# A change to a kernel

A Trainium2 kernel in Tile for eight cores. Each change is traced through the code before it is run; then its result is given, and at the end why.

## The inputs

From the reference program:

~~~python
D_MODEL = 2048
BATCH = 1
SEQ = 256
DEPTH = 1
ATTN_WIDTH = D_MODEL // 2
CONV_WIDTH = D_MODEL - ATTN_WIDTH
HEAD_DIM = 128
N_HEADS = ATTN_WIDTH // HEAD_DIM
IN_COLS = 3 * ATTN_WIDTH + 2 * CONV_WIDTH
BLOCK = 256
TOP_BLOCKS = 3
Q_CHUNK = 16
CONV_K = 31
N_BUCKETS = 32
MAX_DISTANCE = 128
N_GROUPS = 4
EXPERTS_PER_GROUP = 8
N_EXPERTS = N_GROUPS * EXPERTS_PER_GROUP
EXPERT_TOP_K = 2
D_EXPERT = 256
PLE_DIM = 256
ALPHA = (2 * DEPTH) ** 0.25
BETA = (8 * DEPTH) ** -0.25
LN_EPS = 1e-5
kernel_name = "hymba_moba_conformer_hmoe_deepnorm"
_drawn_inputs = setup_float32
def setup_float32(seed: int = 0) -> dict:
    key = jax.random.key(0)
    ks = jax.random.split(key, 24)
    f32 = jnp.float32
    nrm = lambda k, shape, s: jax.random.normal(k, shape, f32) * s
    return {
        "x": nrm(ks[0], (BATCH, SEQ, D_MODEL), 1.0),
        "p": nrm(ks[1], (DEPTH, BATCH, SEQ, PLE_DIM), 1.0),
        "w_in": nrm(ks[2], (DEPTH, D_MODEL, IN_COLS), D_MODEL ** -0.5),
        "conv_w": nrm(ks[3], (DEPTH, CONV_K, CONV_WIDTH), CONV_K ** -0.5),
        "conv_b": nrm(ks[4], (DEPTH, CONV_WIDTH), 0.02),
        "conv_ln_g": 1.0 + nrm(ks[5], (DEPTH, CONV_WIDTH), 0.02),
        "conv_ln_b": nrm(ks[6], (DEPTH, CONV_WIDTH), 0.02),
        "w_out": nrm(ks[7], (DEPTH, ATTN_WIDTH + CONV_WIDTH, D_MODEL), BETA * D_MODEL ** -0.5),
        "rel_bias": nrm(ks[8], (N_BUCKETS, N_HEADS), 0.5),
        "ln1_g": 1.0 + nrm(ks[9], (DEPTH, D_MODEL), 0.02),
        "ln1_b": nrm(ks[10], (DEPTH, D_MODEL), 0.02),
        "router_g_w": nrm(ks[11], (DEPTH, D_MODEL, N_GROUPS), D_MODEL ** -0.5),
        "router_g_b": nrm(ks[12], (DEPTH, N_GROUPS), 0.01),
        "router_e_w": nrm(ks[13], (DEPTH, D_MODEL, N_EXPERTS), D_MODEL ** -0.5),
        "router_e_b": nrm(ks[14], (DEPTH, N_EXPERTS), 0.01),
        "expert_w_gu": nrm(ks[15], (DEPTH, N_EXPERTS, D_MODEL, 2 * D_EXPERT), D_MODEL ** -0.5),
        "expert_w_down": nrm(ks[16], (DEPTH, N_EXPERTS, D_EXPERT, D_MODEL), BETA * D_EXPERT ** -0.5),
        "ln2_g": 1.0 + nrm(ks[17], (DEPTH, D_MODEL), 0.02),
        "ln2_b": nrm(ks[18], (DEPTH, D_MODEL), 0.02),
        "ple_w": nrm(ks[19], (DEPTH, PLE_DIM, D_MODEL), 0.5 * PLE_DIM ** -0.5),
        "ple_gate_w": nrm(ks[20], (DEPTH, D_MODEL, D_MODEL), D_MODEL ** -0.5),
    }
def setup_float32(seed=0):
    import zlib
    import numpy as np
    out = dict(_drawn_inputs(seed))
    spreads = {}
    factors = {'conv_b': 3.532,
     'conv_ln_g': 6.003,
     'conv_ln_b': 5.896,
     'router_g_b': 6.491,
     'router_e_b': 5.383,
     'ln2_g': 2.909,
     'ln2_b': 2.928}
    for name, (base, spread) in spreads.items():
        noise = np.random.default_rng([zlib.crc32(name.encode()), seed]).standard_normal(out[name].shape)
        drawn = base * np.exp(spread * noise) if base else spread * noise
        out[name] = __import__('jax').numpy.asarray(drawn.astype(out[name].dtype))
    for name, factor in factors.items():
        out[name] = (out[name] * factor).astype(out[name].dtype)
    return out
def setup_inputs():
    return {k: jnp.asarray(v).astype(jnp.bfloat16) for k, v in setup_float32(0).items()}
~~~

## The kernel

This version passes the check below. Parts that the changes do not touch are left out, as marked.

~~~python
import math
import numpy as np
from concourse import mybir
import concourse.bass as bass
from concourse.libnrt import logical_to_physical_core_id, CoreAddress
from concourse.replica_groups import get_dma_mask_from_physical
BF = mybir.dt.bfloat16
F32 = mybir.dt.float32
I32 = mybir.dt.int32
ALU = mybir.AluOpType
ACT = mybir.ActivationFunctionType
AX = mybir.AxisListType.X
MESH = ("core_a", "core_b", "hbm")
GROUPS = [list(range(8))]
ALPHA = 2.0 ** 0.25
EPS = 1e-5
NEG = -1e30
CAP = 64
def input_shard_spec():
    return {
        "conv_w": (None, None, MESH),
        "conv_b": (None, MESH),
        "conv_ln_g": (None, MESH),
        "conv_ln_b": (None, MESH),
        "rel_bias": (None, MESH),
        "expert_w_gu": (None, MESH, None, None),
        "expert_w_down": (None, MESH, None, None),
        "ple_w": (None, None, MESH),
        "ple_gate_w": (None, None, MESH),
    }
def _route(arm, rank):
    base = arm.logical - arm.logical % 8
    me = logical_to_physical_core_id(base + arm.logical % 8, arm.node_id_4)
    to = logical_to_physical_core_id(base + rank, arm.node_id_4)
    peer = CoreAddress.from_physical(to)
    return dict(pid=peer.pnc, routing_id=peer.rid, dma_engine_mask=get_dma_mask_from_physical(me, to))
def _engines_in(arm, rank):
    base = arm.logical - arm.logical % 8
    to = logical_to_physical_core_id(base + rank, arm.node_id_4)
    return sum(get_dma_mask_from_physical(logical_to_physical_core_id(base + r, arm.node_id_4), to).bit_count() for r in range(8) if r != rank)
def _bucket_onehot():
    n_b, max_d = 32, 128
    x = np.arange(384)
# ... lines 44 to 57 left out
def kernel(tc, ins, outs):
    nc = tc.nc
    V, S, T, G = nc.vector, nc.scalar, nc.tensor, nc.gpsimd
    onehot_dram = nc.inline_tensor(_bucket_onehot(), name="bucket_onehot")
    sync_dep = mybir.DependencyInfo(mybir.DependencyClass.Sync, mybir.DependencyReason.DATA)
    def send(cc, k, out, in_, **pattern):
        inc = cc.remote_dma_broadcast_einops(out, in_, remote_sem=cc.sems[k], **pattern)
        cc.wait_inc(cc.sems[k], inc, acquire=[out])
# ... lines 66 to 75 left out
    ):
# ... lines 77 to 80 left out
        def rstd_of(sums, nm, m=1.0, r=None):
            mean = ap.tile([128, 2], F32, name=nm + "_m")
            V.tensor_scalar(mean[:], sums[:, 0:2], 1.0 / m, None, op0=ALU.mult)
            v = ap.tile([128, 2], F32, name=nm + "_v")
            V.tensor_scalar(v[:], sums[:, 2:4], 1.0 / m, EPS, op0=ALU.mult, op1=ALU.add)
            for i in range(2):
                V.scalar_tensor_tensor(v[:, i:i + 1], mean[:, i:i + 1], mean[:, i:i + 1], v[:, i:i + 1], op0=ALU.mult, op1=ALU.subtract)
            last = V.tensor_scalar(v[:], v[:], -1.0, EPS, op0=ALU.mult, op1=ALU.max)
            r = ap.tile([128, 2], F32, name=nm + "_r") if r is None else r
            G.tensor_tensor(r[:, 0:2], v[:], nhalf[:], op=ALU.pow)
            mean_last.append(last)
            return mean, r
        wsrc = cp.tile([128, 128], BF, name="wsrc")
        V.memset(wsrc[:], 0.0)
        wps_ = pwm.tile([128, 512], F32, name="wm")
        def keep_clock(n, after=None, w=512):
            if after is None:
                for _ in range(n):
                    T.matmul(wps_[:, 0:w], wsrc[:], wsrc[:].unsqueeze(1).broadcast_to([128, w // 128, 128]), start=True, stop=True)
            else:
                with tc.issue_after(after.ins):
                    for _ in range(n):
                        T.matmul(wps_[:, 0:w], wsrc[:], wsrc[:].unsqueeze(1).broadcast_to([128, w // 128, 128]), start=True, stop=True)
        keep_clock(9)
        warm_act = cp.tile([1, 1], F32, name="warm_act")
        V.memset(warm_act[:], 0.0)
        S.activation(warm_act[:], warm_act[:], ACT.Tanh)
        diag = bp.tile([128, 31, 128], BF, name="diag", tag="big")
        xx = bp.tile([128, 2, 2048], BF, name="xx", tag="big")
        x = xx[:, 0, :].rearrange("p (i f) -> p i f", i=2)
        xT = xx[:, 1, :].rearrange("p (k t) -> p k t", k=8)
        paced = []
        def stream(out, in_, depth=4):
            d = nc.sync.dma_start(out=out, in_=in_)
            if len(paced) >= depth:
                tc.add_manual_dep(d.ins, paced[-depth].ins.name, sync_dep, reason="pace the weight stream")
            paced.append(d)
            return d
        def after(d, op):
            tc.add_manual_dep(d.ins, op.ins.name, sync_dep, reason="the exchange goes first")
        later = []
        cwt = cp.tile([31, 128], BF, name="cwt")
        S.dma_start(out=cwt[:], in_=ins["conv_w"][0])
        gu0 = wp.tile([128, 16, 512], BF, name="wgu0", tag="wgu0")
        S.dma_start(out=gu0[:, 0:2, :], in_=ins["expert_w_gu"][0, 0].rearrange("(k p) c -> p k c", p=128)[:, 0:2, :])
        relb = cp.tile([33, 1], BF, name="relb")
        V.memset(relb[:], NEG)
        S.dma_start(out=relb[0:32, :], in_=ins["rel_bias"][:, :])
        oh_f = tp_.tile([33, 384], F32, name="oh_f", tag="t2k")
        S.dma_start(out=oh_f[:], in_=onehot_dram[:])
        cbr = cp.tile([1, 128], BF, name="cbr")
        S.dma_start(out=cbr[:], in_=ins["conv_b"][:, :])
        for i in range(2):
            nc.sync.dma_start(out=x[:, i, :], in_=ins["x"][0, i * 128:(i + 1) * 128, bass.ds((pid & 1) * 1024, 1024)])
        wi = wp.tile([128, 5, 8, 256], BF, name="wi", tag="wdn")
        for j in (4, 3, 0, 1, 2):
            src = ins["w_in"][0, bass.ds((pid & 1) * 1024, 1024), bass.ds((pid & 6) * 128 + j * 1024, 256)].rearrange("(k p) c -> p k c", p=128)
            for kh in range(2):
                stream(wi[:, j, kh * 4:kh * 4 + 4], src[:, kh * 4:kh * 4 + 4])
        wo = wp.tile([128, 2, 2048], BF, name="wo", tag="wo")
        for r in (0, 1):
            for hh in range(2):
                d = stream(wo[:, r, hh * 1024:(hh + 1) * 1024], ins["w_out"][0, bass.ds(pid * 128 + r * 1024, 128), hh * 1024:(hh + 1) * 1024])
                if r == 0 and hh == 0:
                    wo_first = d
        cgb = cp.tile([128, 2, 128], BF, name="cgb")
        later.append(nc.sync.dma_start(out=cgb[:, 0, :], in_=ins["conv_ln_g"][0].partition_broadcast(128)))
        later.append(nc.sync.dma_start(out=cgb[:, 1, :], in_=ins["conv_ln_b"][0].partition_broadcast(128)))
        xown = ap.tile([128, 2, 256], BF, name="xown", tag="xown")
        for i in range(2):
            later.append(nc.sync.dma_start(
                out=xown[:, i, :],
                in_=ins["x"][0, bass.ds(pid * 16 + i * 128, 16), :].rearrange("a (q n) -> q a n", q=8),
            ))
        lnp = {}
        def load_ln(nm):
            t = cp.tile([128, 256], BF, name=nm + "_t")
            src = ins[nm][0]
            later.append(nc.sync.dma_start(out=t[:], in_=bass.AP(tensor=src.tensor, offset=src.offset, ap=[[256, 8], [0, 16], [1, 256]])))
            lnp[nm] = t
        load_ln("ln1_g")
        load_ln("ln1_b")
        wrg = cp.tile([128, 8, 8], BF, name="wrg")
        later.append(nc.sync.dma_start(out=wrg[:], in_=ins["router_g_w"][0].rearrange("(q f h) e -> f q (h e)", q=8, h=2)))
        wre = cp.tile([128, 8, 64], BF, name="wre")
        later.append(nc.sync.dma_start(out=wre[:], in_=ins["router_e_w"][0].rearrange("(q f h) e -> f q (h e)", q=8, h=2)))
        rb = cp.tile([32, 36], BF, name="rb")
        later.append(nc.sync.dma_start(out=rb[:, 0:4], in_=ins["router_g_b"][0].partition_broadcast(32)))
        later.append(nc.sync.dma_start(out=rb[:, 4:36], in_=ins["router_e_b"][0].partition_broadcast(32)))
        load_ln("ln2_g")
        load_ln("ln2_b")
        wple = wp.tile([128, 2, 256], BF, name="wple")
        later.append(nc.sync.dma_start(out=wple[:], in_=ins["ple_w"][0].rearrange("(k p) c -> p k c", p=128)))
        pt_in = ap.tile([128, 2, 256], BF, name="pt_in")
        later.append(nc.sync.dma_start(out=pt_in[:], in_=ins["p"][0, 0].rearrange("(i p) f -> p i f", p=128)))
        gst = ap.tile([32, 128], BF, name="gst")
        later.append(nc.sync.dma_start(out=gst[0:16, :], in_=ins["ln2_g"][0].rearrange("(k p) -> k p", p=128)))
        later.append(nc.sync.dma_start(out=gst[16:32, :], in_=ins["ln2_b"][0].rearrange("(k p) -> k p", p=128)))
        wgu = []
        def load_gu(j):
            g = gu0 if j == 0 else wp.tile([128, 16, 512], BF, name=f"wgu{j}", tag=f"wgu{j}")
            src = ins["expert_w_gu"][0, j].rearrange("(k p) c -> p k c", p=128)
            for k in range(1 if j == 0 else 0, 8):
                stream(g[:, k * 2:(k + 1) * 2, :], src[:, k * 2:(k + 1) * 2, :])
            wgu.append(g)
        for j in range(3):
            load_gu(j)
        idb = cp.tile([128, 128], BF, name="idb")
        G.memset(idb[:], 1.0)
        G.affine_select(out=idb[:], in_=idb[:], pattern=[[-1, 128]], compare_op=ALU.is_equal, fill=0.0, base=0, channel_multiplier=1)
        flip = cp.tile([128, 128], BF, name="flip")
        G.memset(flip[:], 1.0)
        G.affine_select(out=flip[:], in_=flip[:], pattern=[[1, 128]], compare_op=ALU.is_equal, fill=0.0, base=-127, channel_multiplier=1)
        upper = cp.tile([128, 128], BF, name="upper")
        G.memset(upper[:], 1.0)
        G.affine_select(out=upper[:], in_=upper[:], pattern=[[1, 128]], compare_op=ALU.is_gt, fill=0.0, base=0, channel_multiplier=-1)
        ones_b = cp.tile([128, 128], BF, name="ones_b")
        G.memset(ones_b[:], 1.0)
        sel = cp.tile([128, 2, 32], BF, name="sel")
        G.memset(sel[:], 0.0)
        ft = cp.tile([16, 8, 16], BF, name="ft")
        G.memset(ft[:], 1.0)
        G.affine_select(out=ft[:], in_=ft[:], pattern=[[0, 8], [1, 16]], compare_op=ALU.is_equal, fill=0.0, base=0, channel_multiplier=-1)
        nhalf = cp.tile([128, 2], F32, name="nhalf")
        G.memset(nhalf[:], -0.5)
        idf = cp.tile([128, 128], F32, name="idf")
        G.tensor_copy(idf[:], idb[:])
        iota_i = cp.tile([128, CAP], I32, name="iota_i")
        G.iota(iota_i[:], pattern=[[1, CAP]], base=1, channel_multiplier=0)
        iota_f = cp.tile([128, CAP], F32, name="iota_f")
        G.tensor_copy(iota_f[:], iota_i[:])
        oh_b = cp.tile([33, 384], BF, name="oh_b")
        G.tensor_copy(oh_b[:], oh_f[:])
        tps = [ptp.tile([128, 4, 256], BF, name="tp") for c in range(2)]
# ... lines 215 to 221 left out
        cps = ptp.tile([128, 128], BF, name="tp")
        T.transpose(cps[:, 0:31], cwt[:], idb[0:31, 0:31])
        cparh = cp.tile([128, 31], F32, name="cparh")
        V.tensor_scalar(cparh[:], cps[:, 0:31], 0.5, None, op0=ALU.mult)
        bps_ = psm.tile([128, 512], F32, name="sm")
        T.matmul(bps_[:, 0:128], ft[:].rearrange("p q a -> p (q a)"), ft[:].rearrange("p q a -> p (q a)"), start=True, stop=True)
        blk = cp.tile([128, 128], F32, name="blk")
# ... lines 229 to 231 left out
        bps = psm.tile([128, 512], F32, name="sm")
        T.matmul(bps[0:1, 0:384], relb[:], oh_b[:], start=True, stop=True)
        rv = cp.tile([1, 384], BF, name="rv")
        S.copy(rv[:], bps[0:1, 0:384])
        hank = cp.tile([128, 256], BF, name="hank")
        rva = rv[:]
        G.dma_start(out=hank[:], in_=bass.AP(tensor=rva.tensor, offset=rva.offset, ap=[list(rva.ap[0]), [1, 128], [1, 256]]))
        st_r = ap.tile([128, 8, 4], F32, name="st_r")
        cw = ap.tile([128, 2, 4], F32, name="cw")
        most8 = ap.tile([1, 8], F32, name="most8")
        pr_s = bp.tile([128, 5, 256], F32, name="pr_s", tag="big")
        pr_r = bp.tile([128, 5, 256], F32, name="pr_r", tag="big")
        mixr = bp.tile([128, 2, 8, 256], BF, name="mixr", tag="big")
        H = bp.tile([128, 8, 2, 256], BF, name="H", tag="big")
        with tc.collective(replica_groups=GROUPS, shared_outs=[pr_r[:], st_r[:], mixr[:], H[:], cw[:], most8[:]], sems=9) as ca:
            def project(j):
                ps = psm.tile([128, 512], F32, name="sm") if j == 2 else pmm.tile([128, 512], F32, name="mm")
                for b in range(2):
                    for k in range(8):
                        if j == 2:
                            T.matmul(ps[:, b * 256:(b + 1) * 256], xT[:, k, b * 128:(b + 1) * 128], wi[:, j, k, :], start=k == 0, stop=k == 7)
                        else:
                            T.matmul(ps[:, b * 256:(b + 1) * 256], wi[:, j, k, b * 128:(b + 1) * 128], xT[:, k, :], start=k == 0, stop=k == 7)
                return ps
            def block(ps, j, side):
                if j == 2:
                    return ps[:].rearrange("p (i c) -> p i c", i=2)[:, :, bass.ds(side * 128, 128)]
                return ps[:, bass.ds(side * 256, 256)]
            def view(t, j):
                return t[:, j, :].rearrange("p (i c) -> p i c", i=2) if j == 2 else t[:, j, :]
            def exchange(k, lo, hi):
                for arm in tc.SwitchCoreId([mybir.EngineType.Pool], n=128):
                    route = _route(arm, (arm.logical % 8) ^ 1)
                    assert route["dma_engine_mask"].bit_count() == 16
                    ca.remote_dma(pr_r[:, lo:hi], pr_s[:, lo:hi], remote_sem=ca.sems[k], **route)
                ca.wait_inc(ca.sems[k], 16, acquire=[pr_r[:, lo:hi]])
# ... lines 268 to 279 left out
            kps = project(1)
            S.copy(view(pr_s, 1), block(kps, 1, 1 - half_s))
            exchange(6, 0, 2)
            th = tp_.tile([128, 256], F32, name="th", tag="t1k")
            V.tensor_tensor(th[:], block(gps, 4, half_v), view(pr_r, 4), op=ALU.add)
            S.activation(th[:], th[:], ACT.Tanh, scale=0.5)
            at_ = tp_.tile([128, 256], F32, name="at_", tag="t1k")
            V.tensor_tensor(at_[:], block(aps, 3, half_v), view(pr_r, 3), op=ALU.add)
            upad = ap.tile([128, 288], BF, name="upad")
            V.memset(upad[:, 0:30], 0.0)
            V.scalar_tensor_tensor(upad[:, 30:286], th[:], 1.0, at_[:], op0=ALU.add, op1=ALU.mult)
            cgh = cp.tile([128, 2, 128], F32, name="cgh")
            G.tensor_scalar(cgh[:, 0, :], cgb[:, 0, :], 0.5, None, op0=ALU.mult)
            G.tensor_scalar(cgh[:, 1, :], cgb[:, 1, :], 0.5, None, op0=ALU.mult)
            yps = pmm.tile([128, 512], F32, name="mm")
            for i in range(2):
                for k in range(31):
                    T.matmul(yps[:, i * 128:(i + 1) * 128], upad[:, k + i * 128:k + i * 128 + 128], diag[:, k, :], start=k == 0, stop=False)
                last_mm = T.matmul(yps[:, i * 128:(i + 1) * 128], ones_b[0:1, :], cbr[:], start=False, stop=True)
            st_s = ap.tile([128, 4], F32, name="st_s")
            ysq = tp_.tile([128, 256], F32, name="ysq", tag="t1k")
            for i in range(2):
                V.tensor_reduce(st_s[:, i:i + 1], yps[:, i * 128:(i + 1) * 128], axis=AX, op=ALU.add)
                sq_op = S.activation(ysq[:, i * 128:(i + 1) * 128], yps[:, i * 128:(i + 1) * 128], ACT.Square, accum_out=st_s[:, 2 + i:3 + i])
            send(ca, 0, st_r[:], st_s[:], repeat="R p f -> S p R f")
            qT = ap.tile([128, 256], BF, name="qT")
            V.scalar_tensor_tensor(qT[:], block(qps, 0, half_v), scale_q, view(pr_r, 0), op0=ALU.mult, op1=ALU.add)
            kT = ap.tile([128, 256], BF, name="kT")
            k_op = V.tensor_tensor(kT[:], block(kps, 1, half_v), view(pr_r, 1), op=ALU.add)
            probs = ap.tile([128, 2, 256], BF, name="probs", tag="probs")
            for i in range(2):
                w = 128 * (i + 1)
                sp = pmm.tile([128, 512], F32, name="mm")
                T.matmul(sp[:, 0:w], qT[:, i * 128:(i + 1) * 128], kT[:, 0:w], start=True, stop=False)
                qk_mm = T.matmul(sp[:, 0:w], flip[:], hank[:, 128 * (1 - i):128 * (1 - i) + w], start=False, stop=True)
                with tc.issue_after(sq_op.ins):
                    mx = ap.tile([128, 1], F32, name=f"mx{i}")
                    V.tensor_reduce(mx[:], sp[:, 0:w], axis=AX, op=ALU.max, negate=True)
                    pe = tp_.tile([128, 256], F32, name=f"pe{i}", tag="t1k")
                    sm = ap.tile([128, 1], F32, name=f"smx{i}")
                    S.activation(pe[:, 0:w], sp[:, 0:w], ACT.Exp, bias=mx[:], accum_out=sm[:])
                    rs = ap.tile([128, 1], F32, name=f"rs{i}")
                    V.reciprocal(rs[:], sm[:])
                    V.tensor_scalar(probs[:, i, 0:w], pe[:, 0:w], rs[:], None, op0=ALU.mult)
            with tc.issue_after(qk_mm.ins):
                vps = project(2)
            v_op = S.copy(view(pr_s, 2), block(vps, 2, 1 - half_s))
            after(paced[14], k_op)
            after(paced[15], sq_op)
            for d in paced[16:20]:
                after(d, v_op)
            exchange(8, 2, 3)
            cst = ap.tile([128, 4], F32, name="cst")
            V.tensor_reduce(cst[:], st_r[:].rearrange("p r f -> p f r"), axis=AX, op=ALU.add)
            cmu, crs = rstd_of(cst, "cv", 1024.0)
            ptt = ptp.tile([128, 3, 128], BF, name="tp")
            for n, (i, jt) in enumerate(((0, 0), (1, 0), (1, 1))):
                ptt_tp = T.transpose(ptt[:, n, :], probs[:, i, jt * 128:(jt + 1) * 128], idb[:])
            keep_clock(6, ptt_tp, 256)
            yc = tp_.tile([128, 256], F32, name="yc", tag="t1k")
            yt = tp_.tile([128, 256], F32, name="yt", tag="t1k")
            ysl = ap.tile([128, 2, 128], BF, name="ysl")
            for i in range(2):
                V.scalar_tensor_tensor(yc[:, i * 128:(i + 1) * 128], yps[:, i * 128:(i + 1) * 128], cmu[:, i:i + 1], cgh[:, 0, :], op0=ALU.subtract, op1=ALU.mult)
            for i in range(2):
                yc_op = V.scalar_tensor_tensor(yc[:, i * 128:(i + 1) * 128], yc[:, i * 128:(i + 1) * 128], crs[:, i:i + 1], cgh[:, 1, :], op0=ALU.mult, op1=ALU.add)
            S.activation(yt[:], yc[:], ACT.Tanh)
            vt = ap.tile([128, 2, 128], BF, name="vt")
            with tc.issue_after(yc_op.ins):
              V.tensor_tensor(vt[:], block(vps, 2, half_v), view(pr_r, 2), op=ALU.add)
            pTt = ap.tile([128, 3, 128], BF, name="pTt")
            with tc.issue_after(yc_op.ins):
                V.tensor_copy(pTt[:], ptt[:])
            ops_ = pmm.tile([128, 512], F32, name="mm")
            T.matmul(ops_[:, 0:128], vt[:, 0, :], pTt[:, 0, :], start=True, stop=True)
            T.matmul(ops_[:, 128:256], vt[:, 0, :], pTt[:, 1, :], start=True, stop=False)
            pv_mm = T.matmul(ops_[:, 128:256], vt[:, 1, :], pTt[:, 2, :], start=False, stop=True)
            catT = ap.tile([128, 2, 256], BF, name="catT", tag="catT")
            cat_op = S.copy(catT[:, 0, :], ops_[:, 0:256])
            V.scalar_tensor_tensor(ysl[:].rearrange("p i c -> p (i c)"), yt[:], 1.0, yc[:], op0=ALU.add, op1=ALU.mult)
            ytp = ptp.tile([128, 256], BF, name="tp")
            for i in range(2):
                T.transpose(ytp[:, i * 128:(i + 1) * 128], ysl[:, i, :], idb[:])
            V.tensor_copy(catT[:, 1, :], ytp[:])
            mixs = bp.tile([128, 8, 2, 256], BF, name="mixs", tag="big")
            of = bp.tile([128, 2, 8, 256], BF, name="of", tag="big")
            n_ev = 0
            for i in range(2):
                for nb in range(4):
                    ps = pmm.tile([128, 512], F32, name="mm")
                    for r in range(2):
                        mix_mm = T.matmul(ps[:], catT[:, r, i * 128:(i + 1) * 128], wo[:, r, nb * 512:(nb + 1) * 512], start=r == 0, stop=r == 1)
                    mix_cp = (V.tensor_copy if n_ev % 2 == 0 else S.copy)(mixs[:, nb * 2:nb * 2 + 2, i, :], ps[:].rearrange("p (q n) -> p q n", q=2))
                    if n_ev == 6:
                        with tc.issue_after(mix_cp.ins):
                            V.memset(of[:], 0.0)
                    if n_ev == 7:
                        for d in paced[24:28]:
                            after(d, mix_cp)
                    n_ev += 1
                send(ca, 1 if i == 0 else 7, mixr[:, i], mixs[:, :, i, :], rearrange="R (S a) q f -> S (R a) q f", sizes={"a": 16, "q": 8})
            keep_clock(22, pv_mm, 256)
            load_gu(3)
            wdn = wp.tile([128, 8, 2048], BF, name="wdn", tag="wdn")
            srd = ins["expert_w_down"][0].rearrange("j (k p) c -> p (j k) c", p=128)
            for nb in range(4):
                for jp in range(4):
                    stream(wdn[:, jp * 2:jp * 2 + 2, nb * 512:(nb + 1) * 512], srd[:, jp * 2:jp * 2 + 2, nb * 512:(nb + 1) * 512])
            wg = wp.tile([128, 16, 256], BF, name="wg", tag="wo")
            srg = ins["ple_gate_w"][0].rearrange("(k p) c -> p k c", p=128)
            for k in range(4):
                stream(wg[:, k * 4:(k + 1) * 4, :], srg[:, k * 4:(k + 1) * 4, :])
            def stats_of(pss, mm, resid, nm):
                st = ap.tile([128, 4], F32, name=nm + "st")
                z = tp_.tile([128, 2, 256], F32, name=nm + "z", tag="t2k")
                sq = tp_.tile([128, 2, 256], F32, name=nm + "sq", tag="t2k")
                for i in range(2):
                    V.scalar_tensor_tensor(z[:, i, :], resid[:, i, :], ALPHA, pss[i][:, 0:256], op0=ALU.mult, op1=ALU.add, accum_out=st[:, i:i + 1])
                    S.activation(sq[:, i, :], z[:, i, :], ACT.Square, accum_out=st[:, 2 + i:3 + i])
                sps = psm.tile([128, 512], F32, name="sm")
                smm = T.matmul(sps[:, 0:4], blk[:], st[:], start=True, stop=True)
# ... lines 401 to 404 left out
            h = ap.tile([128, 2, 256], F32, name="h")
            hb = ap.tile([128, 2, 256], BF, name="hb")
            pss = []
            for i in range(2):
                ps = pmm.tile([128, 512], F32, name="mm")
# ... lines 410 to 414 left out
            pT = ap.tile([128, 2, 256], BF, name="pT")
            pps = ptp.tile([128, 2, 256], BF, name="tp")
            for i in range(2):
                for k in range(2):
                  with tc.issue_after(l1_mm.ins):
                    T.transpose(pps[:, k, i * 128:(i + 1) * 128], pt_in[:, i, k * 128:(k + 1) * 128], idb[:])
            S.copy(pT[:], pps[:])
            pwp = psm.tile([128, 512], F32, name="sm")
            for i in range(2):
                for k in range(2):
                  with tc.issue_after(l1_mm.ins):
                    T.matmul(pwp[:, i * 256:(i + 1) * 256], pT[:, k, i * 128:(i + 1) * 128], wple[:, k, :], start=k == 0, stop=k == 1)
            pw = ap.tile([128, 2, 256], F32, name="pw")
            S.activation(pw[:].rearrange("p i n -> p (i n)"), pwp[:], ACT.Copy, scale=0.5)
            zg = tp_.tile([128, 2, 256], F32, name="zg", tag="t2k")
            for i in range(2):
                zg_op = G.tensor_tensor(zg[:, i, :], z1[:, i, :], lnp["ln1_g"][:], op=ALU.mult)
            mu1, r1 = rstd_of(ms1, "l1")
            nmu = ap.tile([128, 2], F32, name="nmu")
            V.tensor_scalar(nmu[:], mu1[:], -1.0, None, op0=ALU.mult)
            for i in range(2):
              with tc.issue_after(mean_last[-1].ins):
                V.scalar_tensor_tensor(zg[:, i, :], lnp["ln1_g"][:], nmu[:, i:i + 1], zg[:, i, :], op0=ALU.mult, op1=ALU.add)
            hsum = ap.tile([128, 2], F32, name="hsum")
            for i in range(2):
                V.scalar_tensor_tensor(h[:, i, :], zg[:, i, :], r1[:, i:i + 1], lnp["ln1_b"][:], op0=ALU.mult, op1=ALU.add, accum_out=hsum[:, i:i + 1])
            for i in range(2):
                hb_op = S.copy(hb[:, i, :], h[:, i, :])
            after(paced[31], hb_op)
            send(ca, 2, H[:].rearrange("p q i n -> p q (i n)"), hb[:].rearrange("p i n -> p (i n)"), repeat="R (q a) f -> S (R a) q f", sizes={"a": 16, "q": 8})
            wrb = cp.tile([128, 16, 36], F32, name="wrb")
            with tc.issue_after(zg_op.ins):
                G.tensor_copy(wrb[:, :, 0:4], wrg[:].rearrange("p q (h e) -> p (q h) e", h=2))
                G.tensor_copy(wrb[:, :, 4:36], wre[:].rearrange("p q (h e) -> p (q h) e", h=2))
            hps = ptp.tile([128, 512], F32, name="tp")
# ... lines 450 to 453 left out
            hT = tp_.tile([128, 2, 8, 2, 16], F32, name="hT", tag="t2k")
            for hf in range(2):
                (V.tensor_copy if hf == 0 else S.copy)(hT[:, hf].rearrange("p q i a -> p i q a"), hps[:, hf * 256:(hf + 1) * 256].rearrange("p (i q a) -> p i q a", i=2, q=8))
            lps = psm.tile([128, 512], F32, name="sm")
# ... lines 458 to 464 left out
            lg = ap.tile([32, 36], F32, name="lg")
            V.tensor_tensor(lg[:], lps[0:32, 0:36], rb[:], op=ALU.add)
            ngm = ap.tile([32, 1], F32, name="ngm")
            V.tensor_reduce(ngm[:], lg[:, 0:4], axis=AX, op=ALU.max, negate=True)
            eg = ap.tile([32, 4], F32, name="eg")
            sg = ap.tile([32, 1], F32, name="sg")
            S.activation(eg[:], lg[:, 0:4], ACT.Exp, bias=ngm[:], accum_out=sg[:])
            gneg = ap.tile([32, 4], F32, name="gneg")
            V.tensor_scalar(gneg[:], lg[:, 0:4], ngm[:], -NEG, op0=ALU.add, op1=ALU.mult)
            le = ap.tile([32, 4, 8], F32, name="le")
            V.tensor_tensor(le[:], lg[:, 4:36].rearrange("p (g e) -> p g e", g=4), gneg[:].unsqueeze(2).broadcast_to([32, 4, 8]), op=ALU.add)
            le2 = le[:].rearrange("p g e -> p (g e)")
            t8 = ap.tile([32, 8], F32, name="t8")
            V.max(t8[:], le2)
            ee = ap.tile([32, 1], F32, name="ee")
            S.activation(ee[:], t8[:, 0:1], ACT.Exp, scale=-1.0, bias=t8[:, 1:2])
            m1 = ap.tile([32, 32], F32, name="m1")
            V.tensor_scalar(m1[:], le2, t8[:, 0:1], None, op0=ALU.is_equal)
            m2 = ap.tile([32, 32], F32, name="m2")
            V.tensor_scalar(m2[:], le2, t8[:, 1:2], None, op0=ALU.is_equal)
            den = ap.tile([32, 1], F32, name="den")
            V.scalar_tensor_tensor(den[:], ee[:], 1.0, sg[:], op0=ALU.add, op1=ALU.mult)
            V.reciprocal(den[:], den[:])
            top = V.scalar_tensor_tensor(m1[:], m2[:], ee[:], m1[:], op0=ALU.mult, op1=ALU.add)
            for d in paced[32:36]:
                after(d, top)
            c1 = ap.tile([32, 32], F32, name="c1")
            V.tensor_scalar(c1[:], m1[:], den[:], None, op0=ALU.mult)
            send(ca, 3, cw[:], c1[:], rearrange="R (i a) (S j) -> S (R a) i j", sizes={"i": 2, "a": 16, "j": 4})
            msk = ap.tile([128, 2, 4], BF, name="msk")
            V.tensor_scalar(msk[:], cw[:], 0.0, None, op0=ALU.is_gt)
            cps2 = psm.tile([128, 512], F32, name="sm")
            T.matmul(cps2[:, 0:4], upper[:], msk[:, 0, :], start=True, stop=True)
            T.matmul(cps2[:, 4:8], upper[:], msk[:, 1, :], start=True, stop=False)
            T.matmul(cps2[:, 4:8], ones_b[:], msk[:, 0, :], start=False, stop=True)
            T.matmul(cps2[:, 8:12], ones_b[:], msk[:, 0, :], start=True, stop=False)
            cps_mm = T.matmul(cps2[:, 8:12], ones_b[:], msk[:, 1, :], start=False, stop=True)
            pos = ap.tile([128, 8], F32, name="pos")
            V.scalar_tensor_tensor(pos[:], cps2[:, 0:8], 1.0, msk[:].rearrange("p i j -> p (i j)"), op0=ALU.add, op1=ALU.mult)
            most = ap.tile([1, 1], F32, name="most")
# ... lines 505 to 507 left out
        P = ap.tile([128, 8, CAP], BF, name="P")
        xg = bp.tile([128, 16, 256], BF, name="xg", tag="big")
        yb = bp.tile([128, 2, 4, 512], BF, name="yb", tag="big")
        fs = bp.tile([128, 8, 2, 256], BF, name="fs", tag="big")
        PT = ap.tile([128, 4, 128], BF, name="PT")
        aths = [ap.tile([128, 2, CAP], F32, name=f"ath{j}") for j in range(4)]
        avs = [ap.tile([128, 2, CAP], F32, name=f"av{j}") for j in range(4)]
        acts = [ap.tile([128, 2, CAP], BF, name=f"at{j}") for j in range(4)]
        def Pi(t, i, st):
            return t[:, i * 4 + st * 2:i * 4 + st * 2 + 2, :].rearrange("p j s -> p (j s)")
        def Pall(t, i):
            return t[:, i * 4:(i + 1) * 4, :].rearrange("p j s -> p (j s)")
        gcol = cp.tile([128, 16], F32, name="gcol")
        gcb = cp.tile([128, 32], BF, name="gcb")
        def gate_up(PT, acts, fill):
            for i in range(2):
                V.tensor_tensor(P[:, i * 4:i * 4 + 4], pos[:, i * 4:i * 4 + 4].unsqueeze(2).broadcast_to([128, 4, CAP]), iota_f[:].unsqueeze(1).broadcast_to([128, 4, CAP]), op=ALU.is_equal)
            PW = ap.tile([128, 8, CAP], BF, name="PW", tag="PW")
            G.tensor_tensor(PW[:], P[:], cw[:].rearrange("p i j -> p (i j)").unsqueeze(2).broadcast_to([128, 8, CAP]), op=ALU.mult)
            for kb in range(8):
                ps = pmm.tile([128, 512], F32, name="mm")
# ... lines 529 to 533 left out
            for j in range(4):
                gp = pmm.tile([128, 4, CAP], F32, name="mm")
# ... lines 536 to 547 left out
                if j == 1:
                    tps = ptp.tile([128, 4, 128], BF, name="tp")
# ... lines 550 to 554 left out
                if j == 1 and fill:
                    gtp = ptp.tile([128, 32], BF, name="tp")
# ... lines 557 to 560 left out
                    hsp = psm.tile([128, 512], F32, name="sm")
# ... lines 562 to 566 left out
        def down(nb, acts, y):
            for st in range(2):
                ps = pmm.tile([128, 512], F32, name="mm")
                for k in range(2):
                    for jj in range(2):
                        j = st * 2 + jj
                        T.matmul(ps[jj * CAP:(jj + 1) * CAP, :], acts[j][:, k, :], wdn[:, j * 2 + k, nb * 512:(nb + 1) * 512], start=k == 0, stop=k == 1, tile_position=(0, jj * CAP))
                if st == 0:
                    V.tensor_scalar(y(st, nb), ps[:], 0.5, None, op0=ALU.mult)
                else:
                    S.activation(y(st, nb), ps[:], ACT.Copy, scale=0.5)
        def combine(nb, PT, y, accumulate):
            for i in range(2):
                ps = pmm.tile([128, 512], F32, name="mm")
                for st in range(2):
                    mm = T.matmul(ps[:], PT[:, st * 2 + i, :], y(st, nb), start=st == 0, stop=st == 1)
                dst = fs[:, nb * 2:nb * 2 + 2, i, :]
                src = ps[:].rearrange("p (q n) -> p q n", q=2)
                if accumulate:
                    V.tensor_tensor(dst, src, dst, op=ALU.add)
                else:
                    (V.tensor_copy if i == 0 else S.copy)(dst, src)
            return mm
        def y_main(st, nb):
            return yb[:, st, nb, :]
        gate_up(PT, acts, True)
        fr = bp.tile([128, 4, 2, 512], BF, name="fr", tag="big")
        def to_owners(cb, k, dst, nb):
            inc = cb.remote_dma_broadcast_einops(dst[:, nb], fs[:, nb * 2:nb * 2 + 2].rearrange("p q i n -> p q (i n)"), remote_sem=cb.sems[k], rearrange="R (S a) q f -> S (R a) q f", sizes={"a": 16, "q": 2})
            return inc
        gwc = ap.tile([128, 256], F32, name="gwc")
        cbc = ap.tile([128, 256], F32, name="cbc")
        with tc.collective(replica_groups=GROUPS, shared_outs=[fr[:]], sems=4) as cb:
# ... lines 600 to 607 left out
            cbp = pmm.tile([128, 512], F32, name="mm")
# ... lines 609 to 613 left out
            for nb in range(4):
                cb.wait_inc(cb.sems[nb], incs[nb], acquire=[fr[:, nb]])
        gT = yb[:].rearrange("p s b f -> p (s b f)").rearrange("p (i r f) -> p i r f", i=2, r=8)
        h2c = ap.tile([128, 2, 256], BF, name="h2c")
        rst = ap.tile([128, 4], F32, name="rst")
        h2b = ap.tile([128, 2, 256], BF, name="h2b")
        h2T = ap.tile([128, 2, 16, 2, 8], BF, name="h2T", tag="catT")
        late = [mybir.EngineType.PE, mybir.EngineType.DVE, mybir.EngineType.Activation, mybir.EngineType.Pool, mybir.EngineType.SP]
        def finish(cd, k, again):
            nm = "l3" if again else "l2"
            pss = [pmm.tile([128, 512], F32, name="mm") for i in range(2)]
# ... lines 625 to 634 left out
            for i in range(2):
                tp2 = ptp.tile([128, 2, 128], F32, name="tp")
# ... lines 637 to 640 left out
            if not again:
                keep_clock(6, l2_tp, 256)
                for hh in range(2):
                    S.activation(gwc[hh * 64:(hh + 1) * 64, :], cbp[0:64, 0:256], ACT.Copy, scale=-1.0)
                    S.copy(cbc[hh * 64:(hh + 1) * 64, :], cbp[64:128, 0:256])
            rm = ap.tile([128, 4], F32, name="rm" + nm)
            mu2, _ = rstd_of(ms2, nm, 1.0, rm)
            V.tensor_tensor(rm[:, 2:4], mu2[:], rm[:, 0:2], op=ALU.mult)
            send(cd, k + 2, rst[:], rm[0:16, :], repeat="R a i -> S (R a) i")
            for i in range(2):
                V.scalar_tensor_tensor(z2[:, i, :], z2[:, i, :], mu2[:, i:i + 1], lnp["ln2_g"][:], op0=ALU.subtract, op1=ALU.mult)
                V.scalar_tensor_tensor(h2b[:, i, :], z2[:, i, :], rm[:, i:i + 1], lnp["ln2_b"][:], op0=ALU.mult, op1=ALU.add)
            send(cd, k + 3, h2c[:].rearrange("p i n -> p (i n)"), h2b[:].rearrange("p i n -> p (i n)"), rearrange="R (S a) f -> S (R a) f", sizes={"a": 16})
            base = tp_.tile([128, 2, 256], F32, name="base", tag="t2k")
            for i in range(2):
                V.scalar_tensor_tensor(base[:, i, :], gwc[:], rst[:, 2 + i:3 + i], cbc[:], op0=ALU.mult, op1=ALU.add)
            for i in range(2):
                gv = gT[:, i].rearrange("p r (a h q) -> p (r a) h q", h=2, q=8)
                parts = ((0, 256),) if i == 0 else ((0, 128), (128, 128))
                for lo, w in parts:
                    c = slice(lo, lo + w)
                    dst = hb[:, i, c] if again else of[:, i, 0, c]
                    ps = pmm.tile([128, 512], F32, name="mm")
                    for kk in range(16):
                        T.matmul(ps[:, 0:w], gv[:, :, kk % 2, kk // 2], wg[:, kk, c], start=kk == 0, stop=kk == 15)
                    tg = tp_.tile([128, 256], F32, name=f"tg{i}", tag="t1k")
                    first = V.scalar_tensor_tensor(tg[:, 0:w], ps[:, 0:w], rst[:, i:i + 1], base[:, i, c], op0=ALU.mult, op1=ALU.add)
                    if i == 1 and lo == 0 and not again:
                        tc.add_manual_dep(first.ins, prev_o.ins.name, mybir.DependencyInfo(mybir.DependencyClass.NoSync, mybir.DependencyReason.DATA), reason="finish the first half first")
# ... lines 670 to 685 left out
        all_most = ap.tile([1, 1], F32, name="all_most")
        V.tensor_reduce(all_most[:], most8[:], axis=AX, op=ALU.max)
        most_i = ap.tile([1, 1], I32, name="most_i")
# ... lines 689 to 706 left out
~~~

## The check

Each version is built for the chip and then run in the instruction-level simulator with its race detector on. The run must end, and the outputs must be finite and agree with the reference within bounds. A version can fail by a data race, a semaphore race, a deadlock, NaN or inf, wrong values, a read of memory that it has not written, or a refusal by the build. The simulator fills memory that was never written with NaN and refuses most reads of bytes that still belong to an earlier tile. Tile gives a tile its slot at its first write; tiles of one tag take their slots in the order in which the code first writes them, while other ready work may be reordered; a deadlock over slots is found when the kernel is built.

## Change 1, to the kernel above

~~~diff
--- before.py
+++ after.py
@@ -143,32 +143,32 @@
                 d = stream(wo[:, r, hh * 1024:(hh + 1) * 1024], ins["w_out"][0, bass.ds(pid * 128 + r * 1024, 128), hh * 1024:(hh + 1) * 1024])
                 if r == 0 and hh == 0:
                     wo_first = d
-        cgb = cp.tile([128, 2, 128], BF, name="cgb")
-        later.append(nc.sync.dma_start(out=cgb[:, 0, :], in_=ins["conv_ln_g"][0].partition_broadcast(128)))
-        later.append(nc.sync.dma_start(out=cgb[:, 1, :], in_=ins["conv_ln_b"][0].partition_broadcast(128)))
+        cgb = cp.tile([1, 2, 128], BF, name="cgb")
+        later.append(nc.sync.dma_start(out=cgb[:, 0, :], in_=ins["conv_ln_g"][:, :]))
+        later.append(nc.sync.dma_start(out=cgb[:, 1, :], in_=ins["conv_ln_b"][:, :]))
         xown = ap.tile([128, 2, 256], BF, name="xown", tag="xown")
         for i in range(2):
             later.append(nc.sync.dma_start(
                 out=xown[:, i, :],
                 in_=ins["x"][0, bass.ds(pid * 16 + i * 128, 16), :].rearrange("a (q n) -> q a n", q=8),
             ))
-        lnp = {}
-        def load_ln(nm):
-            t = cp.tile([128, 256], BF, name=nm + "_t")
-            src = ins[nm][0]
-            later.append(nc.sync.dma_start(out=t[:], in_=bass.AP(tensor=src.tensor, offset=src.offset, ap=[[256, 8], [0, 16], [1, 256]])))
-            lnp[nm] = t
-        load_ln("ln1_g")
-        load_ln("ln1_b")
+        gu0_src = ins["expert_w_gu"][0, 0].rearrange("(k p) c -> p k c", p=128)
+        def gu0_piece(k):
+            stream(gu0[:, k * 2:(k + 1) * 2, :], gu0_src[:, k * 2:(k + 1) * 2, :])
+        lnr = cp.tile([8, 4, 256], BF, name="lnr")
+        for n, nm in enumerate(("ln1_g", "ln1_b")):
+            later.append(nc.sync.dma_start(out=lnr[:, n, :], in_=ins[nm][0].rearrange("(q n) -> q n", q=8)))
+        gu0_piece(1)
         wrg = cp.tile([128, 8, 8], BF, name="wrg")
         later.append(nc.sync.dma_start(out=wrg[:], in_=ins["router_g_w"][0].rearrange("(q f h) e -> f q (h e)", q=8, h=2)))
         wre = cp.tile([128, 8, 64], BF, name="wre")
         later.append(nc.sync.dma_start(out=wre[:], in_=ins["router_e_w"][0].rearrange("(q f h) e -> f q (h e)", q=8, h=2)))
+        gu0_piece(2)
+        for n, nm in enumerate(("ln2_g", "ln2_b")):
+            later.append(nc.sync.dma_start(out=lnr[:, 2 + n, :], in_=ins[nm][0].rearrange("(q n) -> q n", q=8)))
         rb = cp.tile([32, 36], BF, name="rb")
         later.append(nc.sync.dma_start(out=rb[:, 0:4], in_=ins["router_g_b"][0].partition_broadcast(32)))
         later.append(nc.sync.dma_start(out=rb[:, 4:36], in_=ins["router_e_b"][0].partition_broadcast(32)))
-        load_ln("ln2_g")
-        load_ln("ln2_b")
         wple = wp.tile([128, 2, 256], BF, name="wple")
         later.append(nc.sync.dma_start(out=wple[:], in_=ins["ple_w"][0].rearrange("(k p) c -> p k c", p=128)))
         pt_in = ap.tile([128, 2, 256], BF, name="pt_in")
@@ -176,14 +176,16 @@
         gst = ap.tile([32, 128], BF, name="gst")
         later.append(nc.sync.dma_start(out=gst[0:16, :], in_=ins["ln2_g"][0].rearrange("(k p) -> k p", p=128)))
         later.append(nc.sync.dma_start(out=gst[16:32, :], in_=ins["ln2_b"][0].rearrange("(k p) -> k p", p=128)))
-        wgu = []
+        wgu = [gu0]
+        for k in range(3, 8):
+            gu0_piece(k)
         def load_gu(j):
-            g = gu0 if j == 0 else wp.tile([128, 16, 512], BF, name=f"wgu{j}", tag=f"wgu{j}")
+            g = wp.tile([128, 16, 512], BF, name=f"wgu{j}", tag=f"wgu{j}")
             src = ins["expert_w_gu"][0, j].rearrange("(k p) c -> p k c", p=128)
-            for k in range(1 if j == 0 else 0, 8):
+            for k in range(8):
                 stream(g[:, k * 2:(k + 1) * 2, :], src[:, k * 2:(k + 1) * 2, :])
             wgu.append(g)
-        for j in range(3):
+        for j in range(1, 3):
             load_gu(j)
         idb = cp.tile([128, 128], BF, name="idb")
         G.memset(idb[:], 1.0)
@@ -201,6 +203,9 @@
         ft = cp.tile([16, 8, 16], BF, name="ft")
         G.memset(ft[:], 1.0)
         G.affine_select(out=ft[:], in_=ft[:], pattern=[[0, 8], [1, 16]], compare_op=ALU.is_equal, fill=0.0, base=0, channel_multiplier=-1)
+        e8 = cp.tile([8, 8, 16], BF, name="e8")
+        G.memset(e8[:], 1.0)
+        G.affine_select(out=e8[:], in_=e8[:], pattern=[[1, 8], [0, 16]], compare_op=ALU.is_equal, fill=0.0, base=0, channel_multiplier=-1)
         nhalf = cp.tile([128, 2], F32, name="nhalf")
         G.memset(nhalf[:], -0.5)
         idf = cp.tile([128, 128], F32, name="idf")
@@ -288,9 +293,6 @@
             upad = ap.tile([128, 288], BF, name="upad")
             V.memset(upad[:, 0:30], 0.0)
             V.scalar_tensor_tensor(upad[:, 30:286], th[:], 1.0, at_[:], op0=ALU.add, op1=ALU.mult)
-            cgh = cp.tile([128, 2, 128], F32, name="cgh")
-            G.tensor_scalar(cgh[:, 0, :], cgb[:, 0, :], 0.5, None, op0=ALU.mult)
-            G.tensor_scalar(cgh[:, 1, :], cgb[:, 1, :], 0.5, None, op0=ALU.mult)
             yps = pmm.tile([128, 512], F32, name="mm")
             for i in range(2):
                 for k in range(31):
@@ -324,9 +326,8 @@
             with tc.issue_after(qk_mm.ins):
                 vps = project(2)
             v_op = S.copy(view(pr_s, 2), block(vps, 2, 1 - half_s))
-            after(paced[14], k_op)
-            after(paced[15], sq_op)
-            for d in paced[16:20]:
+            after(paced[16], sq_op)
+            for d in paced[17:21]:
                 after(d, v_op)
             exchange(8, 2, 3)
             cst = ap.tile([128, 4], F32, name="cst")
@@ -336,6 +337,12 @@
             for n, (i, jt) in enumerate(((0, 0), (1, 0), (1, 1))):
                 ptt_tp = T.transpose(ptt[:, n, :], probs[:, i, jt * 128:(jt + 1) * 128], idb[:])
             keep_clock(6, ptt_tp, 256)
+            cgh = cp.tile([128, 2, 128], F32, name="cgh")
+            cgp = ptp.tile([128, 512], F32, name="tp")
+            with tc.issue_after(ptt_tp.ins):
+                T.matmul(cgp[:, 0:256], ones_b[0:1, :], cgb[:].rearrange("p a c -> p (a c)"), start=True, stop=True)
+            with tc.issue_after(sq_op.ins):
+                S.activation(cgh[:].rearrange("p a c -> p (a c)"), cgp[:, 0:256], ACT.Copy, scale=0.5)
             yc = tp_.tile([128, 256], F32, name="yc", tag="t1k")
             yt = tp_.tile([128, 256], F32, name="yt", tag="t1k")
             ysl = ap.tile([128, 2, 128], BF, name="ysl")
@@ -362,6 +369,14 @@
                 T.transpose(ytp[:, i * 128:(i + 1) * 128], ysl[:, i, :], idb[:])
             V.tensor_copy(catT[:, 1, :], ytp[:])
             mixs = bp.tile([128, 8, 2, 256], BF, name="mixs", tag="big")
+            lnt = cp.tile([128, 4, 256], BF, name="lnt")
+            for n in range(2):
+                lnps = ptp.tile([128, 512], F32, name="tp")
+                with tc.issue_after(pv_mm.ins):
+                    T.matmul(lnps[:], e8[:].rearrange("p q a -> p (q a)"), lnr[:, n * 2:n * 2 + 2, :].rearrange("p g n -> p (g n)"), start=True, stop=True)
+                with tc.issue_after(cat_op.ins):
+                    S.copy(lnt[:, n * 2:n * 2 + 2, :].rearrange("p g n -> p (g n)"), lnps[:])
+            lnp = {nm: lnt[:, n, :] for n, nm in enumerate(("ln1_g", "ln1_b", "ln2_g", "ln2_b"))}
             of = bp.tile([128, 2, 8, 256], BF, name="of", tag="big")
             n_ev = 0
             for i in range(2):
@@ -374,7 +389,7 @@
                         with tc.issue_after(mix_cp.ins):
                             V.memset(of[:], 0.0)
                     if n_ev == 7:
-                        for d in paced[24:28]:
+                        for d in paced[25:29]:
                             after(d, mix_cp)
                     n_ev += 1
                 send(ca, 1 if i == 0 else 7, mixr[:, i], mixs[:, :, i, :], rearrange="R (S a) q f -> S (R a) q f", sizes={"a": 16, "q": 8})
@@ -384,7 +399,7 @@
             srd = ins["expert_w_down"][0].rearrange("j (k p) c -> p (j k) c", p=128)
             for nb in range(4):
                 for jp in range(4):
-                    stream(wdn[:, jp * 2:jp * 2 + 2, nb * 512:(nb + 1) * 512], srd[:, jp * 2:jp * 2 + 2, nb * 512:(nb + 1) * 512])
+                    stream(wdn[:, jp * 2:jp * 2 + 2, nb * 512:(nb + 1) * 512], srd[:, jp * 2:jp * 2 + 2, nb * 512:(nb + 1) * 512], 4 if nb < 3 else 7)
             wg = wp.tile([128, 16, 256], BF, name="wg", tag="wo")
             srg = ins["ple_gate_w"][0].rearrange("(k p) c -> p k c", p=128)
             for k in range(4):
@@ -428,19 +443,19 @@
             S.activation(pw[:].rearrange("p i n -> p (i n)"), pwp[:], ACT.Copy, scale=0.5)
             zg = tp_.tile([128, 2, 256], F32, name="zg", tag="t2k")
             for i in range(2):
-                zg_op = G.tensor_tensor(zg[:, i, :], z1[:, i, :], lnp["ln1_g"][:], op=ALU.mult)
+                zg_op = G.tensor_tensor(zg[:, i, :], z1[:, i, :], lnp["ln1_g"], op=ALU.mult)
             mu1, r1 = rstd_of(ms1, "l1")
             nmu = ap.tile([128, 2], F32, name="nmu")
             V.tensor_scalar(nmu[:], mu1[:], -1.0, None, op0=ALU.mult)
             for i in range(2):
               with tc.issue_after(mean_last[-1].ins):
-                V.scalar_tensor_tensor(zg[:, i, :], lnp["ln1_g"][:], nmu[:, i:i + 1], zg[:, i, :], op0=ALU.mult, op1=ALU.add)
+                V.scalar_tensor_tensor(zg[:, i, :], lnp["ln1_g"], nmu[:, i:i + 1], zg[:, i, :], op0=ALU.mult, op1=ALU.add)
             hsum = ap.tile([128, 2], F32, name="hsum")
             for i in range(2):
-                V.scalar_tensor_tensor(h[:, i, :], zg[:, i, :], r1[:, i:i + 1], lnp["ln1_b"][:], op0=ALU.mult, op1=ALU.add, accum_out=hsum[:, i:i + 1])
+                V.scalar_tensor_tensor(h[:, i, :], zg[:, i, :], r1[:, i:i + 1], lnp["ln1_b"], op0=ALU.mult, op1=ALU.add, accum_out=hsum[:, i:i + 1])
             for i in range(2):
                 hb_op = S.copy(hb[:, i, :], h[:, i, :])
-            after(paced[31], hb_op)
+            after(paced[32], hb_op)
             send(ca, 2, H[:].rearrange("p q i n -> p q (i n)"), hb[:].rearrange("p i n -> p (i n)"), repeat="R (q a) f -> S (R a) q f", sizes={"a": 16, "q": 8})
             wrb = cp.tile([128, 16, 36], F32, name="wrb")
             with tc.issue_after(zg_op.ins):
@@ -486,7 +501,7 @@
             V.scalar_tensor_tensor(den[:], ee[:], 1.0, sg[:], op0=ALU.add, op1=ALU.mult)
             V.reciprocal(den[:], den[:])
             top = V.scalar_tensor_tensor(m1[:], m2[:], ee[:], m1[:], op0=ALU.mult, op1=ALU.add)
-            for d in paced[32:36]:
+            for d in paced[33:37]:
                 after(d, top)
             c1 = ap.tile([32, 32], F32, name="c1")
             V.tensor_scalar(c1[:], m1[:], den[:], None, op0=ALU.mult)
@@ -648,8 +663,8 @@
             V.tensor_tensor(rm[:, 2:4], mu2[:], rm[:, 0:2], op=ALU.mult)
             send(cd, k + 2, rst[:], rm[0:16, :], repeat="R a i -> S (R a) i")
             for i in range(2):
-                V.scalar_tensor_tensor(z2[:, i, :], z2[:, i, :], mu2[:, i:i + 1], lnp["ln2_g"][:], op0=ALU.subtract, op1=ALU.mult)
-                V.scalar_tensor_tensor(h2b[:, i, :], z2[:, i, :], rm[:, i:i + 1], lnp["ln2_b"][:], op0=ALU.mult, op1=ALU.add)
+                V.scalar_tensor_tensor(z2[:, i, :], z2[:, i, :], mu2[:, i:i + 1], lnp["ln2_g"], op0=ALU.subtract, op1=ALU.mult)
+                V.scalar_tensor_tensor(h2b[:, i, :], z2[:, i, :], rm[:, i:i + 1], lnp["ln2_b"], op0=ALU.mult, op1=ALU.add)
             send(cd, k + 3, h2c[:].rearrange("p i n -> p (i n)"), h2b[:].rearrange("p i n -> p (i n)"), rearrange="R (S a) f -> S (R a) f", sizes={"a": 16})
             base = tp_.tile([128, 2, 256], F32, name="base", tag="t2k")
             for i in range(2):
~~~

### Trace

1. The hunks in order.
- `cgb` shrinks from [128, 2, 128] to [1, 2, 128], loaded by two one-row DMAs.
- `load_ln` and its four [128, 256] tiles go; `lnr` [8, 4, 256] comes, with four DMAs. The pieces of `gu0` (k = 1 to 7) are streamed earlier, spread among the `later` loads.
- `wgu = [gu0]`, and `load_gu` runs for j = 1, 2 (and 3 later).
- `e8` [8, 8, 16] is built on GpSimd.
- The GpSimd `cgh` is removed; `paced` indices in `after` change; `cgh` is rebuilt from a matmul into `cgp` (tag "tp") and a ScalarE copy.
- `lnt` [128, 4, 256] is filled from two `lnps` (tag "tp").
- `paced[24:28]` becomes `[25:29]`; the last four `wdn` pieces get depth 7; `paced[31]` becomes `[32]`; `[32:36]` becomes `[33:37]`; `lnp[...]` loses its `[:]`.

2. `cgb` load. `out=cgb[:, 0, :]` is [1, 128]; `ins["conv_ln_g"][:, :]` is sharded on its second dimension by 8, so [1, 128]. This matches `cbr`, loaded from `ins["conv_b"][:, :]` the same way. Both rows are written before the matmul reads `cgb[:]` rearranged to [1, 256].

3. `lnr` load. `ins["ln1_g"][0]` has 2048 elements; `"(q n) -> q n", q=8` gives [8, 256], and `lnr[:, n, :]` is [8, 256]. The n values 0, 1, 2, 3 cover all four rows: n = 0, 1 for ln1 and `2 + n` for ln2. Every byte that the two matmuls read is written.

4. The removed access pattern `[[256, 8], [0, 16], [1, 256]]` put `src[256*q + n]` on partition q*16 + a. The new route is `lnps[p, c] = sum_k e8[k, p] * lnr[k, c]`. For `e8`, the select value is base 0 + (-1)*k + 1*q + 0*a, kept at 1.0 where q - k = 0 and filled with 0 otherwise. Hence column p = q*16 + a has a one in row k = q. Partition 0 gets row 0, partition 70 gets row 4, partition 127 gets row 7. The same values arrive as under the old pattern.

5. Matmul operands. Stationary [8, 128] bf16 and moving [8, 512] bf16 both begin at partition 0. The output [128, 512] F32 is 2048 bytes, one PSUM bank, as the Trainium skill's PSUM page requires of one matmul. One nonzero product per output makes the sum exact in fp32, and the copy to bf16 `lnt` returns the original bf16 value. No rounding is added.

6. `cgp[:, 0:256]`: stationary `ones_b[0:1, :]` [1, 128], moving [1, 256], giving g in columns 0:128 and b in 128:256 on every partition. ScalarE reads PSUM and writes SBUF, `ACT.Copy, scale=0.5`, into `cgh` flat [128, 256] F32. `cgh[:, 0, :]` becomes 0.5*g and `cgh[:, 1, :]` 0.5*b, exactly the former GpSimd results. The readers are the `yc` loops, which come later in the code, so the name is defined there.

7. Tag "tp" slots. Can the new tiles make a cycle? `bufs` of `ptp` is in a left-out stretch (lines 66 to 75); `tps` holds two tiles at once, and after them `cps` takes a slot. First-write order around the change is `ptt`, `cgp`, `ytp`, `lnps` 0, `lnps` 1, then `pps`, `hps`. With two slots: `cgp` needs the tile before `ptt` released, and that is `cps` or older tiles, read by `V.tensor_scalar(cparh...)` much earlier.

8. `ytp` needs `ptt` released, by `V.tensor_copy(pTt[:], ptt[:])`, which waits for `yc_op` in `issue_after`. `yc_op` needs `cgh`, which needs `cgp`, which needs its slot and `ptt_tp`. None needs `ytp`. `ytp` itself needs `ysl`, which needs `yc`. The chain is forward.

9. The matmul into `lnps` 0 needs a free slot of the tag; `cgp`'s is freed by the S.activation of `cgh`, `ptt`'s by `V.tensor_copy(pTt[:], ptt[:])`. That matmul is behind `pv_mm`, which needs `pTt` and `vt`, both behind `yc_op`. `lnps` 1 needs a free slot too: with two slots, that of `lnps` 0 or that of `ytp`, the latter freed by `V.tensor_copy(catT[:, 1, :], ytp[:])`. That copy needs the two transposes, which precede in code. `S.copy` into `lnt` is behind `cat_op`, which needs `pv_mm`. Then `pps` and `hps` need a free slot each; `lnps` 0 and `lnps` 1 are both released by ScalarE copies that need nothing later. If there were only one slot, `cgp` would need the `ptt` read, which `issue_after(yc_op.ins)` puts after `yc_op`, which needs `cgh`, hence `cgp`: a cycle. Is one slot possible? `tps = [ptp.tile(...) for c in range(2)]` makes two tiles; their uses are left out, so those lines do not exclude it by themselves. However, the `tp` tiles there are indexed as a pair, and nothing printed fixes the number at one.

10. PE queue order. `T.matmul(cgp...)` is issued after `ptt_tp`; `keep_clock(6, ptt_tp, 256)` likewise. Neither holds the other. On ScalarE the `cgh` copy is issued after `sq_op`, already earlier than the Exp of the probabilities. It needs `cgp`, whose matmul is behind `ptt_tp`, which needs `probs`, which needs Exp on ScalarE. If ScalarE put the `cgh` copy before Exp, would it deadlock? The scheduler places ready work, and the copy depends on `cgp`, whose matmul follows `ptt_tp`, whose input follows Exp, so the order cannot invert. The edge only adds a lower bound.

11. Stream indices. In the former code: `wi` gives 0 to 9, `wo` gives 10 to 13, `gu0` k=1..7 gives 14 to 20, `wgu1` 21 to 28, `wgu2` 29 to 36, `wgu3` 37 to 44. The new code streams `gu0_piece(1)`, `(2)`, then 3 to 7: again 14 to 20, with the same totals. All `after` indices in the printed lines are at most 36, all issued before the `after` lines, so none is out of range.

12. Can a delayed transfer deadlock? `paced[16]`, `gu0` k=3, waits on `sq_op`; `paced[17:21]` wait on `v_op`; `paced[25:29]` on the eighth `mix_cp`; `paced[32]` on `hb_op`; `paced[33:37]` on `top`. All sit on the SP queue, so whatever follows in that queue is held. Loads queued after `paced[16]` are `gu0` 4 to 7, `wgu1` and onward. The `later` loads: `cgb`, `xown`, ln1, router, ln2, `rb`, `wple`, `pt_in` and `gst` all precede `for k in range(3, 8)` in the code.

13. Do the producers of those waits need something held? `sq_op` needs `yps`, from `upad`, `diag`, `cbr`, and not `gu0`. `v_op` needs `wi` j=2, streams 8 and 9. `mix_cp` needs `wo`, streams 10 to 13, plus `cgb` through `cgh`. `hb_op` needs `lnt`, from `lnr`, plus `xown`. `top` needs `wrg`, `wre`, `rb`. All are issued in the code before index 16, the first one held in the printed lines. Index 14 is now ungated where `k_op` gated it; index 15 likewise from `sq_op`. Those gates only paced traffic: `gu0` is a fresh tile whose pieces k=1 and 2 are not read until `gate_up`.

14. A left-out line uses `later` (and perhaps `wo_first`); its count stays: formerly 2+2+2+2+2+2+1+1+2 = 16, now 2+2+2+2+2+2+1+1+2 = 16. Any indices into it would shift only at ln2 against `rb`; those lines are left out.

15. Depth 7 in `stream`: `paced[-7]` is taken when `len(paced) >= 7`, true by then. `wdn` is under tag "wdn" shared with `wi`; the release rests on Tile's own tracking of `wi` readers, not on pacing. The pieces write disjoint regions.

16. `lnp` readers. `lnt[:, n, :]` is an AP [128, 256], and every printed reader dropped `[:]`. `lnp` is bound inside the `with` for `ca`, before `zg` and `finish` run. Its Pool read `G.tensor_tensor(zg..., lnp["ln1_g"])` is SBUF. `wgu[0] = gu0`, then j = 1, 2, 3: unchanged order.

17. SBUF. `cgb` and the four LN tiles formerly took 512 + 4*512 = 2560 bytes a partition. Now `cgb` 512, `lnr` 2048, `lnt` 2048, `e8` 256 give 4864. Growth is 2304 bytes; no total can be formed since tiles are left out.

18. Forecast: no fault follows from the printed lines. The riskiest new access is the `cgp` tile in tag "tp" while `ptt` is held until after `yc_op`; with two slots it closes on `V.tensor_scalar(cparh[:], cps[:, 0:31], ...)` and the early releases. The remaining risk is a slot cycle if `ptp` had one slot, or the small growth of SBUF. A pass is the expectation.

Verdict before the run: it passes the check (chance of passing: 80 in 100).

### Result

The version passed the check.

## Why change 1 passed

A near version deadlocked:

~~~text
concourse.bass_interp.DeadlockException: Deadlock detected!
Tile sm_941 (needed by I-942, InstMatmult from kernel.py::343) is waiting for a slot of tag 'sm' (without tag= or offset=, a tile's tag is its name) of pool 'ps_sm' (bufs=1); all of that tag's slots are held by sm_771.
If the tiles on a line above must be live at the same time, raise bufs= for their tag or give some of them another tag.
Core 0, ins I-210, InstDMACopy from kernel.py::114 deadlocked waiting for instruction I-1010, InstTensorCopy from kernel.py::387 to complete in instruction I-210
[cut]
~~~

From that version to this one:

~~~diff
--- before.py
+++ after.py
@@ -339,5 +339,5 @@
             keep_clock(6, ptt_tp, 256)
             cgh = cp.tile([128, 2, 128], F32, name="cgh")
-            cgp = psm.tile([128, 512], F32, name="sm")
+            cgp = ptp.tile([128, 512], F32, name="tp")
             with tc.issue_after(ptt_tp.ins):
                 T.matmul(cgp[:, 0:256], ones_b[0:1, :], cgb[:].rearrange("p a c -> p (a c)"), start=True, stop=True)
@@ -372,5 +372,5 @@
             lnt = cp.tile([128, 4, 256], BF, name="lnt")
             for n in range(2):
-                lnps = psm.tile([128, 512], F32, name="sm")
+                lnps = ptp.tile([128, 512], F32, name="tp")
                 with tc.issue_after(pv_mm.ins):
                     T.matmul(lnps[:], e8[:].rearrange("p q a -> p (q a)"), lnr[:, n * 2:n * 2 + 2, :].rearrange("p g n -> p (g n)"), start=True, stop=True)
~~~

The place most easily broken is the slot for `cgp`, because `cgh` now depends on it and `yc_op` depends on `cgh`. The line that keeps it right is `cgp = ptp.tile([128, 512], F32, name="tp")`.

The near version had `cgp = psm.tile([128, 512], F32, name="sm")`. The message says pool `ps_sm` has `bufs=1`, and its refused instruction at `kernel.py::343` is the `cgp` matmul by the position of the diff. The holder `sm_771` is `vps`: `project(2)` takes the last "sm" tile before `cgp`, the tiles of a tag are first written in code order, and the tag has one slot. Its last reader is `V.tensor_tensor(vt[:], block(vps, 2, half_v), ...)` under `tc.issue_after(yc_op.ins)`. So `cgp` waits for `vt`, `vt` for `yc_op`, `yc_op` for `cgh`, and `cgh` for `cgp`. The DMA in the message is likely a paced one gated on `mix_cp`, stuck further down.

In tag "tp" the live neighbour is `ptt`, whose reader `V.tensor_copy(pTt[:], ptt[:])` is also held behind `yc_op`. With one slot the same cycle would close. The pass shows that `cgp` got another slot. The rule, from the message and the code: a tile's first write waits for a free slot of its tag. A deadlock over slots is found when the kernel is built.

On a chip. No chip run of this version is shown, and a pass in the simulator leaves that open.

The trace in hindsight. The forecast was right. Steps 8 and 9 decided it: they follow `cgp` to `cgh` to `yc_op` to the read of `ptt`, and find that the chain runs forward with two slots and closes on itself with one. Step 1 is false in one detail that does not touch the result: only the pieces k = 1 and 2 of `gu0` move up among the `later` loads, and k = 3 to 7 still come after all of them, as step 12 says. Step 8 is too strict in saying that `ytp` needs `ptt` released: any free slot of the tag serves, and the `cgh` copy frees that of `cgp` before `yc_op` runs. Step 9 rested on the left-out `bufs` of `ptp`, guessed from `for c in range(2)`; the pass settles that "tp" has room for `ptt` and `cgp` together, so the one-slot doubt of steps 9 and 18 is gone. The SBUF growth of 2304 bytes in step 17 is settled too, as the build accepted it. Step 14 left open indices into `later` in unprinted lines; the pass shows no harm under the check.

To carry over. When a change gives a value a new PSUM tile and an existing `tc.issue_after` hangs a read on that value's consumer, check which tag the new tile joins: if the delayed read frees that tag's only slot, the build deadlocks.
